# Filter-spectrum normaliser moved inside the transform loop; FFN down projection's split order, tail schedule and tile hand-off reworked

A Trainium2 kernel in raw Bass, reviewed for correctness before it was run.

## The reference

~~~python
import math
import jax
import jax.numpy as jnp
from jax import lax
import numpy as np
import jax, jax.numpy as jnp
D_MODEL = 1024
BATCH = 1
SEQ = 1024
DEPTH = 1
D_MIX = D_MODEL
HEAD_DIM = 64
D_HYENA = D_MIX // 2
D_FOURIER = D_MIX - D_HYENA
N_HYENA_HEADS = D_HYENA // HEAD_DIM
N_FOURIER_GROUPS = D_FOURIER // HEAD_DIM
N_MIX_HEADS = N_HYENA_HEADS + N_FOURIER_GROUPS
D_IN_PROJ = 3 * D_HYENA + D_FOURIER
SHORT_CONV = 3
FILTER_EMB = 33
FILTER_BANDS = (FILTER_EMB - 1) // 2
FILTER_ORDER = 64
N_INNER_MLPS = 2
DECAY_FAST_PCT = 0.3
DECAY_SLOW_PCT = 1.5
DECAY_TARGET = 1e-2
N_GROUPS = 4
EXPERTS_PER_GROUP = 8
N_EXPERTS = N_GROUPS * EXPERTS_PER_GROUP
TOP_K = 2
D_EXPERT = D_MODEL // 2
MOE_BLOCK = 128
EPS = 1e-6
def rmsnorm(x, g):
    xf = x.astype(jnp.float32)
    y = xf * lax.rsqrt(jnp.mean(xf * xf, axis=-1, keepdims=True) + EPS)
    return (y * g.astype(jnp.float32)).astype(x.dtype)
def short_conv_centred(u, w, b):
    L = u.shape[1]
    half = SHORT_CONV // 2
    up = jnp.pad(u, ((0, 0), (half, half), (0, 0)))
    y = b
    for k in range(SHORT_CONV):
        y = y + up[:, k:k + L] * w[k]
    return y
def hyena_filters(L, f_w_in, f_b_in, f_w_mid, f_b_mid, f_freq, f_w_out):
    t = jnp.linspace(0.0, 1.0, L, dtype=jnp.float32)[:, None]
    w = (2.0 * math.pi / L) * jnp.arange(L, dtype=jnp.float32)[:, None]
    f = jnp.linspace(1e-4, FILTER_BANDS - 1, FILTER_BANDS, dtype=jnp.float32)[None, :]
    z = jnp.concatenate([t, jnp.cos(f * w), -jnp.sin(f * w)], axis=-1)
    h = jnp.sin(f_freq[0] * (z @ f_w_in + f_b_in))
    for i in range(N_INNER_MLPS):
        h = jnp.sin(f_freq[i + 1] * (h @ f_w_mid[i] + f_b_mid[i]))
    h = (h @ f_w_out).astype(jnp.float32).reshape(L, 2, D_HYENA)
    max_decay = math.log(DECAY_TARGET) / DECAY_FAST_PCT
    min_decay = math.log(DECAY_TARGET) / DECAY_SLOW_PCT
    deltas = jnp.abs(jnp.linspace(min_decay, max_decay, D_HYENA, dtype=jnp.float32))
    decay = jnp.exp(-t * deltas)
    h = h * decay[:, None, :]
    return h[:, 0], h[:, 1]
def bidirectional_long_conv(u, h_fwd, h_bwd):
    L = u.shape[1]
    k = jnp.concatenate([h_fwd, jnp.zeros_like(h_fwd[:1]), h_bwd[:0:-1]], axis=0)
    k = k / jnp.sum(jnp.abs(k), axis=0, keepdims=True)
    k_f = jnp.fft.rfft(k, n=2 * L, axis=0)
    u_f = jnp.fft.rfft(u, n=2 * L, axis=1)
    return jnp.fft.irfft(u_f * k_f[None], n=2 * L, axis=1)[:, :L]
def hyena_mixer(u, conv_w, conv_b, f_w_in, f_b_in, f_w_mid, f_b_mid, f_freq, f_w_out, f_bias):
    uc = short_conv_centred(u, conv_w, conv_b).astype(jnp.float32)
    x0, x1, v = jnp.split(uc, 3, axis=-1)
    h_fwd, h_bwd = hyena_filters(u.shape[1], f_w_in, f_b_in, f_w_mid, f_b_mid, f_freq, f_w_out)
    z = x1 * v
    z = bidirectional_long_conv(z, h_fwd, h_bwd) + z * f_bias.astype(jnp.float32)
    return x0 * z
def fourier_mixer(u):
    B, L, _ = u.shape
    ug = u.astype(jnp.float32).reshape(B, L, N_FOURIER_GROUPS, HEAD_DIM)
    y = jnp.fft.fftn(ug, axes=(1, 3), norm='ortho').real
    return y.reshape(B, L, D_FOURIER)
def head_rmsnorm(y, g):
    B, L, _ = y.shape
    yh = y.reshape(B, L, N_MIX_HEADS, HEAD_DIM)
    yh = yh * lax.rsqrt(jnp.mean(yh * yh, axis=-1, keepdims=True) + EPS)
    return yh.reshape(B, L, D_MIX) * g.astype(jnp.float32)
def mixer_sublayer(x, norm_g, w_in, conv_w, conv_b, f_w_in, f_b_in, f_w_mid, f_b_mid, f_freq, f_w_out,
                   f_bias, mix_g, w_out):
    h = rmsnorm(x, norm_g)
    proj = h @ w_in
    y_hyena = hyena_mixer(proj[..., :3 * D_HYENA], conv_w, conv_b, f_w_in, f_b_in, f_w_mid, f_b_mid,
                          f_freq, f_w_out, f_bias)
    y_fourier = fourier_mixer(proj[..., 3 * D_HYENA:])
    y = head_rmsnorm(jnp.concatenate([y_hyena, y_fourier], axis=-1), mix_g).astype(x.dtype)
    return x + y @ w_out
def hierarchical_moe(h, w_group, b_group, w_router, b_router, w_gate, w_up, w_down):
    B, L, D = h.shape
    T = B * L
    tok = h.reshape(T, D)
    g_logits = (tok @ w_group).astype(jnp.float32) + b_group.astype(jnp.float32)
    g_sel = jnp.argmax(g_logits, axis=-1)
    p_group = jnp.take_along_axis(jax.nn.softmax(g_logits, axis=-1), g_sel[:, None], axis=-1)[:, 0]
    e_logits = jnp.einsum('td,gde->tge', tok, w_router).astype(jnp.float32) + b_router.astype(jnp.float32)
    e_logits = jnp.take_along_axis(e_logits, g_sel[:, None, None], axis=1)[:, 0]
    top_l, top_i = lax.top_k(e_logits, TOP_K)
    weight = p_group[:, None] * jax.nn.softmax(top_l, axis=-1)
    expert = (g_sel[:, None] * EXPERTS_PER_GROUP + top_i).astype(jnp.int32)
    P = T * TOP_K
    flat_e = expert.reshape(P)
    flat_t = jnp.repeat(jnp.arange(T, dtype=jnp.int32), TOP_K)
    flat_w = weight.reshape(P)
    order = jnp.argsort(flat_e)
    se = flat_e[order]
    counts = jnp.bincount(flat_e, length=N_EXPERTS).astype(jnp.int32)
    starts = jnp.cumsum(counts) - counts
    padded = ((counts + MOE_BLOCK - 1) // MOE_BLOCK) * MOE_BLOCK
    pad_ends = jnp.cumsum(padded)
    pad_starts = pad_ends - padded
    dest = pad_starts[se] + (jnp.arange(P, dtype=jnp.int32) - starts[se])
    n_blocks = -(-P // MOE_BLOCK) + N_EXPERTS
    n_rows = n_blocks * MOE_BLOCK
    row_tok = jnp.zeros((n_rows,), jnp.int32).at[dest].set(flat_t[order])
    row_w = jnp.zeros((n_rows,), jnp.float32).at[dest].set(flat_w[order])
    block_start = jnp.arange(n_blocks, dtype=jnp.int32) * MOE_BLOCK
    block_e = jnp.minimum(jnp.searchsorted(pad_ends, block_start, side='right'), N_EXPERTS - 1)
    def expert_block(args):
        e, rows_tok, rows_w = args
        xb = tok[rows_tok]
        a = xb @ w_gate[e]
        u = xb @ w_up[e]
        y = (jax.nn.silu(a) * u) @ w_down[e]
        return (y * rows_w[:, None].astype(y.dtype)).astype(tok.dtype)
    ys = lax.map(expert_block, (block_e, row_tok.reshape(n_blocks, MOE_BLOCK), row_w.reshape(n_blocks, MOE_BLOCK)))
    out = jnp.zeros((T, D), tok.dtype).at[row_tok].add(ys.reshape(n_rows, D))
    return out.reshape(B, L, D)
def first_inputs(seed: int = 0) -> dict:
    key = jax.random.key(seed)
    ks = jax.random.split(key, 24)
    f32 = jnp.float32
    n = lambda k, shape, s: (jax.random.normal(k, shape, f32) * s)
    return {
        'x': n(ks[0], (BATCH, SEQ, D_MODEL), 1.0),
        'norm1_g': 1.0 + n(ks[1], (DEPTH, D_MODEL), 0.02),
        'w_in': n(ks[2], (DEPTH, D_MODEL, D_IN_PROJ), D_MODEL ** -0.5),
        'conv_w': n(ks[3], (DEPTH, SHORT_CONV, 3 * D_HYENA), SHORT_CONV ** -0.5),
        'conv_b': n(ks[4], (DEPTH, 3 * D_HYENA), 0.02),
        'f_w_in': n(ks[5], (DEPTH, FILTER_EMB, FILTER_ORDER), FILTER_EMB ** -0.5),
        'f_b_in': n(ks[6], (DEPTH, FILTER_ORDER), 0.1),
        'f_w_mid': n(ks[7], (DEPTH, N_INNER_MLPS, FILTER_ORDER, FILTER_ORDER), FILTER_ORDER ** -0.5),
        'f_b_mid': n(ks[8], (DEPTH, N_INNER_MLPS, FILTER_ORDER), 0.1),
        'f_freq': 1.0 + n(ks[9], (DEPTH, N_INNER_MLPS + 1, FILTER_ORDER), 0.1),
        'f_w_out': n(ks[10], (DEPTH, FILTER_ORDER, 2 * D_HYENA), FILTER_ORDER ** -0.5),
        'f_bias': n(ks[11], (DEPTH, D_HYENA), 1.0),
        'mix_g': 1.0 + n(ks[12], (DEPTH, D_MIX), 0.02),
        'w_out': n(ks[13], (DEPTH, D_MIX, D_MODEL), D_MIX ** -0.5),
        'norm2_g': 1.0 + n(ks[14], (DEPTH, D_MODEL), 0.02),
        'w_group': n(ks[15], (DEPTH, D_MODEL, N_GROUPS), D_MODEL ** -0.5),
        'b_group': n(ks[16], (DEPTH, N_GROUPS), 0.01),
        'w_router': n(ks[17], (DEPTH, N_GROUPS, D_MODEL, EXPERTS_PER_GROUP), D_MODEL ** -0.5),
        'b_router': n(ks[18], (DEPTH, N_GROUPS, EXPERTS_PER_GROUP), 0.01),
        'w_gate': n(ks[19], (DEPTH, N_EXPERTS, D_MODEL, D_EXPERT), D_MODEL ** -0.5),
        'w_up': n(ks[20], (DEPTH, N_EXPERTS, D_MODEL, D_EXPERT), D_MODEL ** -0.5),
        'w_down': n(ks[21], (DEPTH, N_EXPERTS, D_EXPERT, D_MODEL), D_EXPERT ** -0.5),
        'final_g': 1.0 + n(ks[22], (D_MODEL,), 0.02),
    }
def first_block(x, norm1_g, w_in, conv_w, conv_b, f_w_in, f_b_in, f_w_mid, f_b_mid, f_freq, f_w_out, f_bias,
              mix_g, w_out, norm2_g, w_group, b_group, w_router, b_router, w_gate, w_up, w_down, final_g):
    for i in range(DEPTH):
        x = mixer_sublayer(x, norm1_g[i], w_in[i], conv_w[i], conv_b[i], f_w_in[i], f_b_in[i], f_w_mid[i],
                           f_b_mid[i], f_freq[i], f_w_out[i], f_bias[i], mix_g[i], w_out[i])
        x = x + hierarchical_moe(rmsnorm(x, norm2_g[i]), w_group[i], b_group[i], w_router[i], b_router[i],
                                 w_gate[i], w_up[i], w_down[i])
    return rmsnorm(x, final_g)
CHUNK = 64
BAND_CHUNKS = 9
ATTN_HEADS = 8
ATTN_WIDTH = ATTN_HEADS * HEAD_DIM
POOL_WINDOWS = (2, 4, 8, 16)
POOL_GROUPS = len(POOL_WINDOWS)
POOL_WIDTH = D_MODEL // 2
POOL_GROUP_DIM = POOL_WIDTH // POOL_GROUPS
MAX_REL_DIST = 256
N_REL = 2 * MAX_REL_DIST + 1
D_FF = 2816
CONV_WIDTH = 3
N_BRANCH = 2
IN_WIDTH = 3 * ATTN_WIDTH + POOL_WIDTH + N_BRANCH * D_MODEL
def rms_norm(x, g):
    xf = x.astype(jnp.float32)
    y = xf * lax.rsqrt(jnp.mean(xf * xf, axis=-1, keepdims=True) + EPS)
    return (y * g.astype(jnp.float32)).astype(x.dtype)
def chunk_band_attention(q, k, v, rel_bias):
    b, s, h, dh = q.shape
    n_chunks = s // CHUNK
    band = BAND_CHUNKS * CHUNK
    lead = (BAND_CHUNKS - 1) * CHUNK
    pad = ((0, 0), (lead, 0), (0, 0), (0, 0))
    k_pad = jnp.pad(k, pad)
    v_pad = jnp.pad(v, pad)
    dist = jnp.arange(CHUNK)[:, None] + lead - jnp.arange(band)[None, :]
    idx = jnp.clip(dist, -MAX_REL_DIST, MAX_REL_DIST) + MAX_REL_DIST
    bias = rel_bias.astype(jnp.float32)[:, idx]
    scale = HEAD_DIM ** -0.5
    key_offsets = jnp.arange(band)
    def one_chunk(c):
        start = c * CHUNK
        q_c = lax.dynamic_slice_in_dim(q, start, CHUNK, axis=1)
        k_c = lax.dynamic_slice_in_dim(k_pad, start, band, axis=1)
        v_c = lax.dynamic_slice_in_dim(v_pad, start, band, axis=1)
        sc = jnp.einsum('bqhd,bkhd->bhqk', q_c, k_c,
                        preferred_element_type=jnp.float32) * scale + bias
        valid = (start - lead + key_offsets) >= 0
        sc = jnp.where(valid[None, None, None, :], sc, -1e30)
        p = jax.nn.softmax(sc, axis=-1).astype(v.dtype)
        return jnp.einsum('bhqk,bkhd->bqhd', p, v_c)
    out = lax.map(one_chunk, jnp.arange(n_chunks))
    return jnp.moveaxis(out, 0, 1).reshape(b, s, h * dh)
def multiscale_pool(u, w_group, scale):
    b, s, c = u.shape
    uf = u.astype(jnp.float32)
    max_w = max(POOL_WINDOWS)
    cs = jnp.pad(jnp.cumsum(uf, axis=1), ((0, 0), (max_w, 0), (0, 0)))
    t = jnp.arange(s)
    outs = []
    for g, w in enumerate(POOL_WINDOWS):
        sl = slice(g * POOL_GROUP_DIM, (g + 1) * POOL_GROUP_DIM)
        win = cs[:, max_w:, sl] - cs[:, max_w - w:max_w - w + s, sl]
        cnt = jnp.minimum(t + 1, w).astype(jnp.float32)[None, :, None]
        outs.append(win / cnt - uf[:, :, sl])
    pooled = jnp.stack(outs, axis=2).astype(u.dtype)
    mixed = jnp.einsum('bsgc,gcd->bsgd', pooled, w_group).reshape(b, s, c)
    return mixed * scale
def conv_gated_ffn(x, w_up, conv_w, conv_b, w_down):
    hu = x @ w_up
    s = hu.shape[1]
    hp = jnp.pad(hu, ((0, 0), (CONV_WIDTH - 1, 0), (0, 0)))
    hc = conv_b + conv_w[CONV_WIDTH - 1] * hu
    for i in range(CONV_WIDTH - 1):
        hc = hc + conv_w[i] * hp[:, i:i + s]
    val, gate = jnp.split(hc, 2, axis=-1)
    return (jax.nn.gelu(gate, approximate=True) * val) @ w_down
def second_inputs(seed: int = 0) -> dict:
    key = jax.random.key(seed)
    ks = jax.random.split(key, 20)
    f32 = jnp.float32
    def nrm(k, shape, s):
        return jax.random.normal(k, shape, f32) * s
    return {
        "x": jax.random.normal(ks[0], (BATCH, SEQ, D_MODEL), f32),
        "norm_mix_pre": 1.0 + nrm(ks[1], (DEPTH, D_MODEL), 0.05),
        "w_in": nrm(ks[2], (DEPTH, D_MODEL, IN_WIDTH), D_MODEL ** -0.5),
        "b_gate": nrm(ks[3], (DEPTH, N_BRANCH * D_MODEL), 0.01),
        "rel_bias": nrm(ks[4], (DEPTH, ATTN_HEADS, N_REL), 0.1),
        "w_attn_out": nrm(ks[5], (DEPTH, ATTN_WIDTH, D_MODEL), ATTN_WIDTH ** -0.5),
        "w_pool_group": nrm(ks[6], (DEPTH, POOL_GROUPS, POOL_GROUP_DIM, POOL_GROUP_DIM), POOL_GROUP_DIM ** -0.5),
        "pool_scale": 1.0 + nrm(ks[7], (DEPTH, POOL_WIDTH), 0.1),
        "w_pool_out": nrm(ks[8], (DEPTH, POOL_WIDTH, D_MODEL), POOL_WIDTH ** -0.5),
        "w_o": nrm(ks[9], (DEPTH, D_MODEL, D_MODEL), D_MODEL ** -0.5),
        "norm_mix_post": 1.0 + nrm(ks[10], (DEPTH, D_MODEL), 0.05),
        "norm_ffn_pre": 1.0 + nrm(ks[11], (DEPTH, D_MODEL), 0.05),
        "w_up": nrm(ks[12], (DEPTH, D_MODEL, 2 * D_FF), D_MODEL ** -0.5),
        "conv_w": nrm(ks[13], (DEPTH, CONV_WIDTH, 2 * D_FF), CONV_WIDTH ** -0.5),
        "conv_b": nrm(ks[14], (DEPTH, 2 * D_FF), 0.01),
        "w_down": nrm(ks[15], (DEPTH, D_FF, D_MODEL), D_FF ** -0.5),
        "norm_ffn_post": 1.0 + nrm(ks[16], (DEPTH, D_MODEL), 0.05),
    }
def second_block(x, norm_mix_pre, w_in, b_gate, rel_bias, w_attn_out, w_pool_group, pool_scale,
              w_pool_out, w_o, norm_mix_post, norm_ffn_pre, w_up, conv_w, conv_b, w_down,
              norm_ffn_post):
    b, s, _ = x.shape
    splits = [ATTN_WIDTH, 2 * ATTN_WIDTH, 3 * ATTN_WIDTH, 3 * ATTN_WIDTH + POOL_WIDTH]
    for l in range(DEPTH):
        h = rms_norm(x, norm_mix_pre[l])
        proj = h @ w_in[l]
        q, k, v, u, gates = jnp.split(proj, splits, axis=-1)
        q = q.reshape(b, s, ATTN_HEADS, HEAD_DIM)
        k = k.reshape(b, s, ATTN_HEADS, HEAD_DIM)
        v = v.reshape(b, s, ATTN_HEADS, HEAD_DIM)
        y_a = chunk_band_attention(q, k, v, rel_bias[l]) @ w_attn_out[l]
        y_b = multiscale_pool(u, w_pool_group[l], pool_scale[l]) @ w_pool_out[l]
        g_a, g_b = jnp.split(jax.nn.sigmoid(gates + b_gate[l]), N_BRANCH, axis=-1)
        mix = (g_a * y_a + g_b * y_b) @ w_o[l]
        x = x + rms_norm(mix, norm_mix_post[l])
        f = conv_gated_ffn(rms_norm(x, norm_ffn_pre[l]), w_up[l], conv_w[l], conv_b[l], w_down[l])
        x = x + rms_norm(f, norm_ffn_post[l])
    return x
def setup_inputs(seed=0):
    out = dict(first_inputs(seed))
    for name, value in second_inputs(seed + 1).items():
        if name != "x":
            out[name + "_2"] = value
    return out
def reference(
    x, norm1_g, w_in, conv_w, conv_b, f_w_in, f_b_in, f_w_mid, f_b_mid, f_freq, f_w_out, f_bias,
    mix_g, w_out, norm2_g, w_group, b_group, w_router, b_router, w_gate, w_up, w_down, final_g,
    norm_mix_pre_2, w_in_2, b_gate_2, rel_bias_2, w_attn_out_2, w_pool_group_2, pool_scale_2,
    w_pool_out_2, w_o_2, norm_mix_post_2, norm_ffn_pre_2, w_up_2, conv_w_2, conv_b_2, w_down_2,
    norm_ffn_post_2,
):
    x = first_block(
        x, norm1_g, w_in, conv_w, conv_b, f_w_in, f_b_in, f_w_mid, f_b_mid, f_freq, f_w_out,
        f_bias, mix_g, w_out, norm2_g, w_group, b_group, w_router, b_router, w_gate, w_up,
        w_down, final_g,
    )
    return second_block(
        x, norm_mix_pre_2, w_in_2, b_gate_2, rel_bias_2, w_attn_out_2, w_pool_group_2,
        pool_scale_2, w_pool_out_2, w_o_2, norm_mix_post_2, norm_ffn_pre_2, w_up_2, conv_w_2,
        conv_b_2, w_down_2, norm_ffn_post_2,
    )
_drawn_inputs = setup_inputs
def setup_inputs(seed=0):
    import zlib
    import numpy as np
    out = dict(_drawn_inputs(seed))
    spreads = {}
    factors = {'f_b_in': 3.695,
     'f_freq': 3.945,
     'b_group': 5.377,
     'b_router': 4.203,
     'b_gate_2': 8.0,
     'rel_bias_2': 6.346,
     'conv_b_2': 6.838}
    for name, (base, spread) in spreads.items():
        noise = np.random.default_rng([zlib.crc32(name.encode()), seed]).standard_normal(out[name].shape)
        drawn = base * np.exp(spread * noise) if base else spread * noise
        out[name] = jnp.asarray(drawn.astype(out[name].dtype))
    for name, factor in factors.items():
        out[name] = (out[name] * factor).astype(out[name].dtype)
    return out
~~~

## The kernel before

This version passed the check below.

Parts that the change does not touch are left out, as marked.

~~~python
from contextlib import ExitStack, contextmanager
import numpy as np
import concourse.bass as bass
from concourse import mybir
ALU = mybir.AluOpType
ACT = mybir.ActivationFunctionType
AX_X = mybir.AxisListType.X
F32 = mybir.dt.float32
I32 = mybir.dt.int32
F32R = mybir.dt.float32r
P = 128
SEQ = 1024
D = 1024
TT = SEQ // P
KT = D // P
BANK = 512
EPS = 1e-6
D_HYENA = 512
HT = D_HYENA // P
HEAD = 64
F_EMB = 33
F_BANDS = (F_EMB - 1) // 2
F_ORDER = 64
HALF = SEQ // 2
JT = HALF // P
TWO_PI = 2.0 * np.pi
GROUPS = 4
PER_GROUP = 8
EXPERTS = GROUPS * PER_GROUP
D_EXPERT = 512
CAP = 88
OVER = 2 * SEQ // (CAP + 1)
FULL_BLOCKS = (SEQ + CAP - 1) // CAP
BLOCKS = EXPERTS + OVER
ROWS = BLOCKS * CAP
NL = GROUPS + EXPERTS
WSLOTS = 3
HEADS = 8
ATT = HEADS * HEAD
CHUNK = 64
BAND = 9 * CHUNK
KEYS = BAND + CHUNK
KEY_TILES = KEYS // P
REL = 256
EXT = P + KEYS - 1
WINDOWS = (2, 4, 8, 16)
D_FF = 2816
FT = D_FF // P
NEG = -1e30
ROUND = 1.5 * 2.0 ** 23
TWO_PI_HIGH = 6.28125
TWO_PI_LOW = TWO_PI - TWO_PI_HIGH
PI_BELOW = 3.1415925
COLS = {}
# ... lines 55 to 60 left out
N_COLS = _at
# ... lines 62 to 65 left out
class Steps:
# ... lines 67 to 69 left out
    def end(self, instruction):
        self.n += 1
        instruction.then_inc(self.sem, 1)
    def wait(self, engine):
        engine.wait_ge(self.sem, self.n)
def product(nc, out, w, x, start, stop):
    (w_high, w_rest), (x_high, x_rest) = w, x
    nc.tensor.matmul(out, w_high, x_high, start=start, stop=False)
# ... lines 78 to 82 left out
class SplitRing:
    def __init__(self, nc, m, mem, name, slots, shape, raw):
        self.nc = nc
        self.raw = raw
        self.high_part = mem.enter_context(nc.sbuf_tensor(f"{name}_high", [P, slots] + shape, F32R))
        self.rest_part = mem.enter_context(nc.sbuf_tensor(f"{name}_rest", [P, slots] + shape, F32R))
# ... lines 89 to 91 left out
        self.used = [m.sem(f"{name}_used{s}") for s in range(slots)]
    def load(self, engine, s, use, source, first=False):
        if not first:
            engine.wait_ge(self.rest_done[s], use)
        engine.dma_start(self.raw[s], source).then_inc(self.raw_in[s], 16)
    def high(self, act, s, use, first=False):
        act.wait_ge(self.raw_in[s], (use + 1) * 16)
        if not first:
            act.wait_ge(self.used[s], use)
        self.nc.scalar.activation(self.high_part[:, s], self.raw[s], ACT.Copy).then_inc(self.high_done[s], 1)
    def rest(self, dve, s, use):
        dve.wait_ge(self.high_done[s], use + 1)
        self.nc.vector.tensor_tensor(self.rest_part[:, s], self.raw[s], self.high_part[:, s].bitcast(F32), ALU.subtract) \
            .then_inc(self.rest_done[s], 1)
    def arrived(self, pe, s, use):
        pe.wait_ge(self.rest_done[s], use + 1)
    def parts(self, s, *at):
        return self.high_part[(slice(None), s) + at], self.rest_part[(slice(None), s) + at]
class WideProduct:
    def __init__(self, nc, m, mem, name, xT, weight, raw, ps):
        def sb(part, shape):
            return mem.enter_context(nc.sbuf_tensor(f"{name}_{part}", shape, F32R))
# ... lines 114 to 121 left out
        self.done = m.sem(f"{name}_tile_done")
    def load(self, engine):
        for k in range(KT):
            if k >= 2:
                engine.wait_ge(self.w_rest, k - 1)
            engine.dma_start(self.raw[k % 2], self.weight[k * P:(k + 1) * P, :]).then_inc(self.raw_in[k % 2], 16)
    def weight_high(self, act, k):
        act.wait_ge(self.raw_in[k % 2], 16 * (k // 2 + 1))
        self.nc.scalar.activation(self.w[0][:, k, :], self.raw[k % 2], ACT.Copy).then_inc(self.w_high, 1)
    def weight_rest(self, dve, k):
        dve.wait_ge(self.w_high, k + 1)
        self.nc.vector.tensor_tensor(self.w[1][:, k, :], self.raw[k % 2], self.w[0][:, k, :].bitcast(F32),
                                     ALU.subtract).then_inc(self.w_rest, 1)
    def tile_high(self, act, t):
        if t >= 2:
            act.wait_ge(self.done, t - 1)
        self.nc.scalar.activation(self.x[0][:, t % 2, :, :], self.xT[:, :, t * P:(t + 1) * P], ACT.Copy) \
            .then_inc(self.x_high, 1)
    def tile_rest(self, dve, t):
        dve.wait_ge(self.x_high, t + 1)
        self.nc.vector.tensor_tensor(self.x[1][:, t % 2, :, :], self.xT[:, :, t * P:(t + 1) * P],
                                     self.x[0][:, t % 2, :, :].bitcast(F32), ALU.subtract).then_inc(self.x_rest, 1)
    def tile_product(self, pe, t, free, count):
        pe.wait_ge(self.x_rest, t + 1)
        if t >= 4:
            pe.wait_ge(free, count)
# ... lines 148 to 155 left out
def filter_spectrum(nc, m, A):
    with ExitStack() as mem:
        def sb(name, shape, dt=F32):
            return mem.enter_context(nc.sbuf_tensor(name, shape, dt))
# ... lines 160 to 176 left out
        ps = mem.enter_context(nc.psum_tensor("filter_ps", [P, 8, BANK], F32))
# ... lines 178 to 217 left out
        def _(pool):
            nc.gpsimd.memset(m.ident[:], 0.0).then_inc(m.consts_set, 1)
            nc.gpsimd.memset(m.ones[:], 1.0).then_inc(m.consts_set, 1)
            pool.wait_ge(m.consts_set, 2)
            nc.gpsimd.affine_select(out=m.ident[:], in_=m.ident[:], compare_op=ALU.not_equal, fill=1.0, base=0,
                                    pattern=[[-1, P]], channel_multiplier=1).then_inc(m.consts_set, 1)
            nc.gpsimd.memset(size[:], 0.0).then_inc(size_step, 1)
            for n in range(2 * JT):
                pool.wait_ge(abs_done, n + 1)
                for way in range(2):
                    pool.wait_ge(size_step, 2 * n + way + 1)
                    nc.gpsimd.tensor_tensor(size[:], size[:], sizes[:, n % 2, way, :], ALU.add).then_inc(size_step, 1)
        @block.tensor
        def _(pe):
            pe.wait_ge(w_in, 7 * 16)
            for layer in range(3):
                if layer:
                    pe.wait_ge(mlp_act, layer)
                for n in range(2):
                    at = n * F_ORDER
                    if layer == 0:
                        w, data = f_w_in[at:at + F_EMB, :], pos[at:at + F_EMB, :]
                    else:
                        w, data = f_w_mid[at:at + F_ORDER, layer - 1, :], hid[at:at + F_ORDER, (layer - 1) % 2, :]
                    last = nc.tensor.matmul(ps[at:at + F_ORDER, 0, :], w, data, start=True, stop=True)
                last.then_inc(mlp_mm, 1)
            pe.wait_ge(mlp_act, 3)
            pe.wait_ge(out_in, 32)
            for n in range(2 * JT):
                par, a = n // JT, n % JT
                if n >= 2:
                    pe.wait_ge(taps_read, n - 1)
                half, within = a // (JT // 2), a % (JT // 2)
                rows = slice(half * F_ORDER, (half + 1) * F_ORDER)
                for way in range(2):
                    last = nc.tensor.matmul(ps[:, 2 + 2 * (n % 2) + way, :],
                                            hid[rows, 0, 2 * P * within + par:2 * P * (within + 1):2],
                                            f_w_out[rows, way * BANK:(way + 1) * BANK], start=True, stop=True)
                last.then_inc(taps_mm, 1)
            pe.wait_ge(size_step, 2 * 2 * JT + 1)
            pe.wait_ge(m.consts_set, 3)
            for c in range(HT):
                last = nc.tensor.matmul(ps[:, 6, c:c + 1], size[:, c * P:(c + 1) * P], m.ones[:, 0:1],
                                        start=True, stop=True)
            last.then_inc(norm_mm, 1)
            pe.wait_ge(lags_done, 2 * JT)
            pe.wait_ge(norm_done, 1)
            for g in range(4):
                if g >= 2:
                    pe.wait_ge(spec_done if g % 2 else even_kept, 1)
                data = lag_sum if g < 2 else lag_dif
                for a in range(JT):
                    n = g * JT + a
                    pe.wait_ge(tab_in[n % 4], 16 * (n // 4 + 1))
                    for f in range(JT):
                        last = nc.tensor.matmul(ps[:, 4 * (g % 2) + f, :], table[:, n % 4, f * P:(f + 1) * P],
                                                data[:, g % 2, a, :], start=(a == 0), stop=(a == JT - 1))
                    last.then_inc(tab_used, 1)
        @block.scalar
        def _(act):
            for layer in range(3):
                act.wait_ge(mlp_arg, layer + 1)
                nc.scalar.activation(hid[:, layer % 2, :], arg[:], ACT.Sin).then_inc(mlp_act, 1)
            for n in range(2 * JT):
                act.wait_ge(taps_set, n + 1)
                if n >= 2:
                    act.wait_ge(size_step, 2 * (n - 1) + 1)
                nc.scalar.activation(sizes[:, n % 2, :, :], taps[:, n % 2, :, :], ACT.Abs).then_inc(abs_done, 1)
            for g in (0, 2):
                act.wait_ge(tab_used, (g + 1) * JT)
                if g:
                    act.wait_ge(spec_done, 1)
                nc.scalar.activation(even_part[:], ps[:, 0:4, :], ACT.Copy).then_inc(even_kept, 1)
        @block.vector
        def _(dve):
# ... lines 293 to 312 left out
            for n in range(2 * JT):
# ... lines 314 to 326 left out
                nc.vector.tensor_tensor(lag_dif[:, par, a, :], taps[:, n % 2, 0, :], taps[:, n % 2, 1, :],
                                        ALU.subtract).then_inc(lags_done, 1)
            dve.wait_ge(norm_mm, 1)
            nc.vector.reciprocal(m.inv_size[:], ps[:, 6, 0:HT]).then_inc(norm_done, 1)
            for trig in range(2):
                dve.wait_ge(even_kept, trig + 1)
# ... lines 333 to 336 left out
def norm_to_T(nc, m, name, hT, gamma=None, gamma_row=None, rows_out=None, x_ready=None, res_out=None,
# ... lines 338 to 340 left out
    with ExitStack() as mem:
        def sb(part, shape, dt=F32):
            return mem.enter_context(nc.sbuf_tensor(f"{name}_{part}", shape, dt))
# ... lines 344 to 352 left out
        ps = mem.enter_context(nc.psum_tensor(f"{name}_ps", [P, 2, KT, P], F32))
# ... lines 354 to 442 left out
        def _(pe):
            for t in range(TT):
                pe.wait_ge(scaled_done, t + 1)
                if t >= 2:
                    pe.wait_ge(full_done if split else out_done, t - 1)
                for k in range(KT):
                    last = nc.tensor.transpose(ps[:, t % 2, k, :], scaled[:, t % 2, k * P:(k + 1) * P], m.ident[:])
# ... lines 450 to 482 left out
def project_first(nc, m, A, hT, ring):
    with ExitStack() as mem:
        sem = m.sem
        S = 2
        COUNT = 4 * HT
        conv = m.res[:, S:S + 2, :]
        zero = m.res[0:CAP, S + 2, :]
        ps = mem.enter_context(nc.psum_tensor("proj_ps", [P, 4, 2, BANK], F32))
# ... lines 491 to 512 left out
        def _(pe):
            def channel_tile(s, q, use, free):
# ... lines 515 to 517 left out
                for half in range(2):
                    cols = slice(half * BANK, (half + 1) * BANK)
                    for k in range(KT):
                        last = product(nc, ps[:, q, half, :], ring.parts(s, k), (hT[0][:, k, cols], hT[1][:, k, cols]),
                                       start=(k == 0), stop=(k == KT - 1))
                last.then_inc(ring.used[s], 1)
            for q in range(4):
                channel_tile(q % S, q, q // S, None)
# ... lines 526 to 529 left out
        def _(act):
            for c in range(COUNT):
                act.wait_ge(ring.used[c % S], c // S + 1)
                if c + S < COUNT:
                    ring.high(act, c % S, c // S + 1)
# ... lines 535 to 541 left out
        def _(dve):
            for c in range(COUNT):
                if c + S < COUNT:
                    ring.rest(dve, c % S, c // S + 1)
                dve.wait_ge(ring.used[c % S], c // S + 1)
                raw = ps[:, c % 4, :, :].rearrange("p h c -> p (h c)")
                if c >= 3 * HT:
# ... lines 549 to 564 left out
def transform_mixes(nc, m, A):
    with ExitStack() as mem:
        def sb(name, shape, dt=F32):
            return mem.enter_context(nc.sbuf_tensor(name, shape, dt))
        sem = m.sem
        SLOTS = 4
        pair = sb("pair", [P, 2 * P])
        znat = sb("znat", [P, 2 * JT, D_HYENA])
        U = sb("U", [P, 2, 2, JT, BANK])
# ... lines 574 to 576 left out
        ps = mem.enter_context(nc.psum_tensor("mix_ps", [P, 8, BANK], F32))
# ... lines 578 to 592 left out
        FWD, DFT, BACK = 0, 4 * JT, 8 * JT
        N_TILES = 12 * JT
# ... lines 595 to 614 left out
        def _(pe):
            def arrived(n):
                pe.wait_ge(tab_in[n % SLOTS], 16 * (n // SLOTS + 1))
            def channel_transform(par):
# ... lines 619 to 635 left out
            for g in range(4):
                if g < 2:
                    pe.wait_ge(z_kept, 2 * JT)
                else:
                    pe.wait_ge(u_done if g % 2 else even_kept, 1)
                for a in range(JT):
                    n = FWD + g * JT + a
# ... lines 643 to 648 left out
            for par in range(2):
                pe.wait_ge(u_done if par else even_kept, 2)
                channel_transform(par)
                pe.wait_ge(chan_kept, (par + 1) * JT)
# ... lines 653 to 661 left out
            for par in range(2):
                pe.wait_ge(four_done if par else four_even, 1)
                for k in range(2 * JT):
                    trig, f = k // JT, k % JT
# ... lines 666 to 674 left out
        def _(act):
            for n in range(2 * JT):
                act.wait_ge(z_turned, n + 1)
                nc.scalar.activation(znat[:, n, :], ps[:, n % 4, :], ACT.Copy).then_inc(z_kept, 1)
            for trig in range(2):
                act.wait_ge(tab_used, FWD + (2 * trig + 1) * JT)
                if trig:
                    act.wait_ge(u_done, 1)
                nc.scalar.activation(even_part[:], ps[:, 0:4, :], ACT.Copy).then_inc(even_kept, 1)
            for par in range(2):
                for a in range(JT):
# ... lines 686 to 690 left out
                    nc.scalar.activation(chan[:, a, :, :].rearrange("p (b c) n -> p b (c n)", b=2), ps[:, b:b + 2, :],
                                         ACT.Copy).then_inc(chan_kept, 1)
                if par == 0:
                    act.wait_ge(tab_used, DFT + 2 * JT)
                    act.wait_ge(u_done, 2)
                    nc.scalar.activation(even_part[:], ps[:, 0:4, :], ACT.Copy).then_inc(four_even, 1)
        @block.gpsimd
        def _(pool):
# ... lines 699 to 746 left out
def head_norm_project(nc, m, A):
    with ExitStack() as mem:
        def sb(name, shape, dt=F32):
            return mem.enter_context(nc.sbuf_tensor(name, shape, dt))
        sem = m.sem
        NH = D // HEAD
# ... lines 753 to 760 left out
        ps = mem.enter_context(nc.psum_tensor("w_out_ps", [P, 4, 2, BANK], F32))
# ... lines 762 to 787 left out
        def _(pe):
            pe.wait_ge(tables_in, 32)
            for c in range(KT):
                pe.wait_ge(odd_squared if c % 2 else even_squared, c // 2 + 1)
                for half in range(2):
                    last = nc.tensor.matmul(ps[0:NH, 0, half, :], pick[:, c, :],
# ... lines 794 to 811 left out
        def _(act):
# ... lines 813 to 818 left out
            act.wait_ge(tables_in, 32)
            nc.scalar.activation(spread_r[:], spread[:], ACT.Copy).then_inc(spread_done, 1)
            act.wait_ge(mean_mm, KT)
            nc.scalar.activation(rstd.rearrange("p (h c) -> p h c", h=2), ps[0:NH, 0, :, :], ACT.Sqrt,
                                 bias=m.eps[0:NH, :]).then_inc(rms_done, 1)
            act.wait_ge(rstd_done, 1)
            nc.scalar.activation(rstd_high[:], rstd, ACT.Copy).then_inc(rstd_done, 1)
            act.wait_ge(normed, KT)
            for t in range(TT):
# ... lines 828 to 851 left out
def first_mixer(nc, m, A):
    with nc.sbuf_tensor("K", [P, 2, 2, JT, BANK], F32) as m.K:
        filter_spectrum(nc, m, A)
        with nc.sbuf_tensor("mixT", [P, KT, SEQ], F32) as m.mixT:
            with nc.sbuf_tensor("zT", [P, HT, SEQ], F32) as m.zT:
                with nc.sbuf_tensor("hT1_high", [P, KT, SEQ], F32R) as high, \
                        nc.sbuf_tensor("hT1_rest", [P, KT, SEQ], F32R) as rest, ExitStack() as mem:
# ... lines 859 to 864 left out
class Router:
    def __init__(self, nc, m, mem):
        def sb(name, shape, dt=F32):
            return mem.enter_context(nc.sbuf_tensor(name, shape, dt))
# ... lines 869 to 877 left out
        self.ps = mem.enter_context(nc.psum_tensor("route_ps", [P, 2, BANK], F32))
# ... lines 879 to 893 left out
class ExpertWeights:
# ... lines 895 to 899 left out
    def add_place(self, nc, mem):
        s = len(self.gate)
        self.gate.append(mem.enter_context(nc.sbuf_tensor(f"w_gate_sb{s}", [P, KT, D_EXPERT], F32)))
        self.up.append(mem.enter_context(nc.sbuf_tensor(f"w_up_sb{s}", [P, KT, D_EXPERT], F32)))
        self.down.append(mem.enter_context(nc.sbuf_tensor(f"w_down_sb{s}", [P, D_EXPERT // P, D], F32)))
    def load(self, engine, A, s, e, used=None):
        for i, (w, name, arrived) in enumerate(((self.gate, "w_gate", self.gate_in), (self.up, "w_up", self.up_in),
                                                (self.down, "w_down", self.down_in))):
            if used is not None:
                engine.wait_ge(*used[i])
            engine.dma_start(w[s][:], A[name][0, bass.ds(e, 1)].rearrange("o (k p) n -> p (o k) n", p=P)) \
                .then_inc(arrived[s], 16)
def route(nc, m, A, router, weights):
    with ExitStack() as mem:
        def sb(name, shape, dt=F32):
            return mem.enter_context(nc.sbuf_tensor(name, shape, dt))
# ... lines 916 to 931 left out
        M = sb("M", [P, 2, TT, EXPERTS])
# ... lines 933 to 1090 left out
def experts(nc, m, A, weights):
    with ExitStack() as mem:
        def sb(name, shape, dt=F32):
            return mem.enter_context(nc.sbuf_tensor(name, shape, dt))
        sem = m.sem
        S = WSLOTS
        FE = D_EXPERT // P
# ... lines 1098 to 1103 left out
        ps_x = mem.enter_context(nc.psum_tensor("x_ps", [P, KT, P], F32))
        ps_h = mem.enter_context(nc.psum_tensor("h_ps", [P, 2, FE, P], F32))
        ps_y = mem.enter_context(nc.psum_tensor("y_ps", [P, 2, BANK], F32))
# ... lines 1107 to 1121 left out
        ROUNDS, REST = EXPERTS // S, EXPERTS % S
        LAST = EXPERTS - 1
        OVER_SLOT = REST
# ... lines 1125 to 1242 left out
        def _(dve):
            def x_out(b, first=False):
# ... lines 1245 to 1247 left out
                nc.vector.tensor_copy(xT[:], ps_x[:, :, 0:CAP]).then_inc(xT_done, 1)
            def hidden(b, first=False):
                dve.wait_ge(up_mm, b + 1)
                dve.wait_ge(act_done, b + 1)
# ... lines 1252 to 1274 left out
def combine(nc, m, A):
    with ExitStack() as mem:
        def sb(name, shape, dt=F32):
            return mem.enter_context(nc.sbuf_tensor(name, shape, dt))
        sem = m.sem
        BUF = 6
# ... lines 1281 to 1338 left out
def mixture(nc, m, A):
    with ExitStack() as mem:
        m.pair_w = mem.enter_context(nc.sbuf_tensor("pair_w", [P, 2, TT], F32))
        m.pair_row = mem.enter_context(nc.sbuf_tensor("pair_row", [P, 2, TT], I32))
        m.over_table = mem.enter_context(nc.sbuf_tensor("over_table", [1, OVER + 1], I32))
        m.row_ids = mem.enter_context(nc.sbuf_tensor("row_ids", [CAP, BLOCKS], I32))
        m.hn_dram = nc.dram_tensor("normed_rows", (SEQ, D), F32).ap()
        with ExitStack() as places:
# ... lines 1347 to 1353 left out
            with nc.sbuf_tensor("hT2", [P, KT, SEQ], F32) as hT:
# ... lines 1355 to 1363 left out
def project_second(nc, m, A, hT, ring):
    with ExitStack() as mem:
        sem = m.sem
        S = 2
        PAD = max(WINDOWS)
        LONG = PAD + SEQ
# ... lines 1370 to 1372 left out
        w_g = mem.enter_context(nc.sbuf_tensor("pool_group_w", [P, HT, P], F32))
        edge = mem.enter_context(nc.sbuf_tensor("pool_edge", [P, len(WINDOWS), PAD], F32))
        pooled = m.attT
        ps = mem.enter_context(nc.psum_tensor("qkvu_ps", [P, 4, 2, BANK], F32))
# ... lines 1377 to 1385 left out
        J = {job: j for j, job in enumerate(jobs)}
# ... lines 1387 to 1389 left out
        NW = len(tiles) + KT // 2
# ... lines 1391 to 1410 left out
        def _(pe):
            for j, (kind, c) in enumerate(jobs):
# ... lines 1413 to 1425 left out
                for half in range(2):
                    cols = slice(half * BANK, (half + 1) * BANK)
                    for k in range(KT):
                        last = product(nc, ps[:, j % 4, half, :], ring.parts(n % S, k),
                                       (hT[0][:, k, cols], hT[1][:, k, cols]), start=(k == 0), stop=(k == KT - 1))
                last.then_inc(ring.used[n % S], 1)
            pe.wait_ge(job_out, len(jobs))
            for kk in range(KT // 2):
                n = len(tiles) + kk
                ring.arrived(pe, n % S, n // S)
                for t in range(TT):
                    here = slice(t * P, (t + 1) * P)
                    for i in range(2):
# ... lines 1439 to 1441 left out
                        last = product(nc, ps[:, t // 2, t % 2, :], (hT[0][:, k, here], hT[1][:, k, here]), w,
                                       start=(k == 0), stop=(k == KT - 1))
                last.then_inc(ring.used[n % S], 1)
        def job_done(engine, j):
            kind, c = jobs[j]
            if kind == "g":
                engine.wait_ge(job_mm, c + 1)
            else:
                n = ring_n[kind, c]
                engine.wait_ge(ring.used[n % S], n // S + 1)
        @block.scalar
        def _(act):
            split = S
            for j, (kind, c) in enumerate(jobs):
# ... lines 1456 to 1469 left out
                if out is not None:
                    nc.scalar.activation(out.rearrange("p (h c) -> p h c", h=2), ps[:, j % 4, :, :], ACT.Copy,
                                         scale=HEAD ** -0.5 if kind == "q" else 1.0).then_inc(job_out, 1)
            while split < NW:
                ring.high(act, split % S, split // S)
                split += 1
            n = NW - 1
            act.wait_ge(ring.used[n % S], n // S + 1)
            for t in range(TT):
                last = nc.scalar.activation(m.v[:, t, :], ps[:, t // 2, t % 2, :], ACT.Copy)
# ... lines 1480 to 1522 left out
WINDOW_STEPS = [sum(i + 2 for i in range(g + 1)) for g in range(HT)]
def band_attention(nc, m, A):
    with ExitStack() as mem:
        def sb(name, shape, dt=F32):
            return mem.enter_context(nc.sbuf_tensor(name, shape, dt))
# ... lines 1528 to 1537 left out
        ps_s = mem.enter_context(nc.psum_tensor("score_ps", [P, 2, 2 * BANK], F32))
        ps_p = mem.enter_context(nc.psum_tensor("prob_ps", [P, 2 * BANK], F32))
        ps_o = mem.enter_context(nc.psum_tensor("att_ps", [P, BANK], F32))
        ps_t = mem.enter_context(nc.psum_tensor("attT_ps", [P, BANK], F32))
# ... lines 1542 to 1555 left out
        ITEMS = [(i, h) for i in reversed(range(TT)) for h in range(HEADS)]
        N = len(ITEMS)
# ... lines 1558 to 1571 left out
        def _(pe):
            def scores(n):
# ... lines 1574 to 1584 left out
                last.then_inc(score_mm, 1)
            def turn(n):
                i, h = ITEMS[n]
                pe.wait_ge(exp_done, n + 1)
# ... lines 1589 to 1680 left out
def gated_mix(nc, m, A, hT):
    with ExitStack() as mem:
        sem = m.sem
        S = 2
        place = [m.res[:, i, :] for i in range(TT)]
        ring = SplitRing(nc, m, mem, "gates_w", S, [KT, P], [place[s].rearrange("p (k c) -> p k c", k=KT) for s in range(S)])
        w_out = mem.enter_context(nc.sbuf_tensor("branches_w", [P, 2, S, HT, P], F32))
        gate = [place[2 + s] for s in range(S)]
        part = [place[4 + s] for s in range(S)]
        ps_g = mem.enter_context(nc.psum_tensor("gates_ps", [P, S, 2, BANK], F32))
        ps_y = mem.enter_context(nc.psum_tensor("branches_ps", [P, S, 2, BANK], F32))
# ... lines 1692 to 1715 left out
        def _(pe):
            def feature_tile(d, odd, use, first=False):
                for s in range(S):
# ... lines 1719 to 1721 left out
                    for half in range(2):
                        cols = slice(half * BANK, (half + 1) * BANK)
                        for k in range(KT):
                            last = product(nc, ps_g[:, s, half, :], ring.parts(s, k), (hT[0][:, k, cols], hT[1][:, k, cols]),
                                           start=(k == 0), stop=(k == KT - 1))
                    last.then_inc(ring.used[s], 1)
                for s, data in enumerate((m.attT, m.poolT)):
                    pe.wait_ge(w_in[s][odd], (use + 1) * 16)
# ... lines 1730 to 1743 left out
        def _(act):
            at, _ = COLS["b_gate_2"]
            def sigmoid(d, first=False, last=False):
                for s in range(S):
                    act.wait_ge(ring.used[s], d + 1)
                    if not last:
                        ring.high(act, s, d + 1)
# ... lines 1751 to 1783 left out
class PostNorm:
    def __init__(self, nc, m, mem, name):
        def sb(part, shape):
            return mem.enter_context(nc.sbuf_tensor(f"{name}_{part}", shape, F32))
# ... lines 1788 to 1808 left out
    def vector_part(self, nc, dve, m, t, ps):
# ... lines 1810 to 1815 left out
        nc.vector.scalar_tensor_tensor(out=self.scaled[:, t % 2, :].rearrange("p (h c) -> p h c", h=2), in0=ps,
                                       scalar=self.rstd[:, t:t + 1],
                                       in1=self.gamma[:].rearrange("p (h c) -> p h c", h=2),
                                       op0=ALU.mult, op1=ALU.mult).then_inc(self.left_psum, 1)
        dve.wait_ge(self.left_psum, t + 1)
        nc.vector.tensor_tensor(m.res[:, t, :], m.res[:, t, :], self.scaled[:, t % 2, :], ALU.add) \
            .then_inc(self.added, 1)
def mix_output(nc, m, A, raw):
    with ExitStack() as mem:
        norm = PostNorm(nc, m, mem, "mix_post")
        ps = mem.enter_context(nc.psum_tensor("w_o_ps", [P, 4, 2, BANK], F32))
# ... lines 1827 to 1829 left out
        def _(sp):
            wide.load(sp)
            sp.dma_start(norm.gamma[:], A["norm_mix_post_2"].to_broadcast([P, D])).then_inc(norm.gamma_in, 16)
            sp.dma_start(m.res[:], m.res_dram.rearrange("(t p) d -> p t d", p=P)).then_inc(norm.res_in, 16)
        @block.tensor
        def _(pe):
# ... lines 1836 to 1862 left out
def ffn_up(nc, m, A, hT, prodT, ring):
    with ExitStack() as mem:
        sem = m.sem
        S = 2
        gates = m.res[:, S:2 * S, :]
        ps = mem.enter_context(nc.psum_tensor("up_ps", [P, 2, S, 2, BANK], F32))
# ... lines 1869 to 1884 left out
        def _(pe):
            def tile(f, odd, first=False):
                for s in range(S):
# ... lines 1888 to 1890 left out
                    for half in range(2):
                        cols = slice(half * BANK, (half + 1) * BANK)
                        for k in range(KT):
                            last = product(nc, ps[:, odd, s, half, :], ring.parts(s, k),
                                           (hT[0][:, k, cols], hT[1][:, k, cols]), start=(k == 0), stop=(k == KT - 1))
                    last.then_inc(ring.used[s], 1)
            for f in range(2):
                tile(f, f, first=True)
# ... lines 1899 to 1902 left out
        def _(act):
            def tile(f, odd, first=False, last=False):
                for s in range(S):
                    act.wait_ge(ring.used[s], f + 1)
                    if not last:
                        ring.high(act, s, f + 1)
# ... lines 1909 to 1937 left out
                            scalar=m.params[:, bass.ds(f + (taps_at + (2 * (2 - back) + s) * FT), 1)],
                            in1=into, op0=ALU.mult, op1=ALU.add).then_inc(done[s], 1)
                dve.wait_ge(gelu, f + 1)
                value = tile_of(f, odd, 0)
                nc.vector.tensor_tensor(value, value, gates[:, odd, :], ALU.mult).then_inc(prod, 1)
            with dve.Fori(0, FT // 2 - 1) as i:
                for odd in range(2):
                    tile(i * 2 + odd, odd)
            tile(FT - 2, 0)
            tile(FT - 1, 1, last=True)
def ffn_down(nc, m, A, prodT):
    with ExitStack() as mem:
        sem = m.sem
        S = 3
        QUAD = 4
        N = 2 * FT
        raw = mem.enter_context(nc.sbuf_tensor("w_down_raw", [P, S, D], F32))
        ring = SplitRing(nc, m, mem, "w_down_2", S, [D], [raw[:, s, :] for s in range(S)])
        x_high = mem.enter_context(nc.sbuf_tensor("prod_high", [P, S, QUAD * P], F32R))
        x_rest = mem.enter_context(nc.sbuf_tensor("prod_rest", [P, S, QUAD * P], F32R))
        norm = PostNorm(nc, m, mem, "ffn_post")
        ps = mem.enter_context(nc.psum_tensor("down_ps", [P, QUAD, 2, BANK], F32))
        x_high_done = sem("prod_high_done")
        x_rest_done = sem("prod_rest_done")
        stored = sem("stored")
        block = mem.enter_context(nc.Block())
        def hidden(n):
            return prodT[:, n % FT, n // FT * QUAD * P:(n // FT + 1) * QUAD * P]
        @block.sync
        def _(sp):
            for n in range(N):
                f = n % FT
                ring.load(sp, n % S, n // S, A["w_down_2"][0, f * P:(f + 1) * P, :], first=(n < S))
                if n == S:
                    sp.dma_start(norm.gamma[:], A["norm_ffn_post_2"].to_broadcast([P, D])).then_inc(norm.gamma_in, 16)
                    sp.dma_start(m.res[:], m.res_dram.rearrange("(t p) d -> p t d", p=P)).then_inc(norm.res_in, 16)
            for t in range(TT):
                sp.wait_ge(norm.added, t + 1)
                sp.dma_start(A["out"][0, t * P:(t + 1) * P, :], m.res[:, t, :]).then_inc(stored, 16)
            sp.wait_ge(stored, 16 * TT)
        @block.tensor
        def _(pe):
            for n in range(N):
                turn, f, s = n // FT, n % FT, n % S
                ring.arrived(pe, s, n // S)
                pe.wait_ge(x_rest_done, n + 1)
                for q in range(QUAD):
                    if turn and f == 0:
                        pe.wait_ge(norm.left_psum, q + 1)
                    here = slice(q * P, (q + 1) * P)
                    for half in range(2):
                        last = product(nc, ps[:, q, half, :], (x_high[:, s, here], x_rest[:, s, here]),
                                       ring.parts(s, slice(half * BANK, (half + 1) * BANK)),
                                       start=(f == 0), stop=(f == FT - 1))
                last.then_inc(ring.used[s], 1)
        def quad_done(engine, turn):
            n = (turn + 1) * FT - 1
            engine.wait_ge(ring.used[n % S], n // S + 1)
        @block.scalar
        def _(act):
            for n in range(N):
                ring.high(act, n % S, n // S, first=(n < S))
                nc.scalar.activation(x_high[:, n % S, :], hidden(n), ACT.Copy).then_inc(x_high_done, 1)
                if n == FT + S - 1:
                    quad_done(act, 0)
                    for t in range(QUAD):
                        norm.scalar_part(nc, act, m, t, ps[:, t, :, :])
            quad_done(act, 1)
            for t in range(QUAD, TT):
                norm.scalar_part(nc, act, m, t, ps[:, t % QUAD, :, :])
        @block.vector
        def _(dve):
            for n in range(N):
                ring.rest(dve, n % S, n // S)
                dve.wait_ge(x_high_done, n + 1)
                nc.vector.tensor_tensor(x_rest[:, n % S, :], hidden(n), x_high[:, n % S, :].bitcast(F32), ALU.subtract) \
                    .then_inc(x_rest_done, 1)
                if n == FT + S - 1:
                    for t in range(QUAD):
                        norm.vector_part(nc, dve, m, t, ps[:, t, :, :])
            for t in range(QUAD, TT):
                norm.vector_part(nc, dve, m, t, ps[:, t % QUAD, :, :])
def second_block(nc, m, A):
    m.res_dram = nc.dram_tensor("residual", (SEQ, D), F32).ap()
    m.bias_rows = nc.dram_tensor("bias_rows", (HEADS, P, EXT), F32).ap()
    m.bias_copied = m.sem("bias_copied")
    with ExitStack() as mem:
        m.mixT = mem.enter_context(nc.sbuf_tensor("mixT2", [P, KT, SEQ], F32))
        with ExitStack() as mem2:
            def sb(name, shape, dt=F32):
                return mem2.enter_context(nc.sbuf_tensor(name, shape, dt))
            m.attT = sb("attT", [P, HT, SEQ])
            m.poolT = sb("poolT", [P, HT, SEQ])
            hT = sb("hT3_high", [P, KT, SEQ], F32R), sb("hT3_rest", [P, KT, SEQ], F32R)
            m.qT = m.mixT[:, 0:HT, :]
            m.kT = m.mixT[:, HT:2 * HT, :]
            with nc.sbuf_tensor("v", [P, TT, ATT], F32) as m.v:
                with ExitStack() as mem3:
                    ring = qkvu_ring(nc, m, mem3)
                    sources = [A["w_in_2"][0].rearrange("(k p) n -> p k n", p=P)[:, :, at:at + P]
                               for at in (3 * ATT, 3 * ATT + P)]
                    def copy_bias(sp):
# ... lines 2040 to 2046 left out
        with nc.sbuf_tensor("w_o_raw", [P, 2, D], F32) as raw:
            mix_output(nc, m, A, [raw[:, i, :] for i in range(2)])
    with nc.sbuf_tensor("prodT", [P, FT, SEQ], F32) as prodT:
        with nc.sbuf_tensor("hT4_high", [P, KT, SEQ], F32R) as high, nc.sbuf_tensor("hT4_rest", [P, KT, SEQ], F32R) as rest, \
# ... lines 2051 to 2065 left out
class Shared:
    def __init__(self, nc, ctx):
        def sb(name, shape, dt=F32):
            return ctx.enter_context(nc.sbuf_tensor(name, shape, dt))
# ... lines 2070 to 2077 left out
        self.y_dram = nc.dram_tensor("expert_rows", (ROWS, D), F32).ap()
# ... lines 2079 to 2082 left out
    def section(self, nc):
        whole, made = self.sem, []
        def sem(name):
            made.append(nc.alloc_semaphore(name))
# ... lines 2087 to 2151 left out
def kernel(**inputs):
# ... lines 2153 to 2156 left out
    for name, a in _laid_out(inputs).items():
        arrays[f"in_{name}_dram"] = a
        A[name] = nc.dram_tensor(f"in_{name}_dram", a.shape, mybir.dt.from_np(a.dtype), kind="ExternalInput").ap()
    A["out"] = nc.dram_tensor("out_0_dram", (1, SEQ, D), F32, kind="ExternalOutput").ap()
# ... lines 2161 to 2164 left out
~~~

## The change

The filter section no longer holds the first group of transform products behind the tap-size sum. The ones-matmul and its reciprocal now sit between group 0 and group 1, just before bank 6 is needed. In the down projection the activation splits run ahead of the weight splits, so they need not wait for the weight DMA. The last three contraction steps are walked tile by tile with a new per-tile semaphore, so the closing norms and stores overlap the remaining matmuls.

~~~diff
--- before.py
+++ after.py
@@ -253,17 +253,18 @@
                     last = nc.tensor.matmul(ps[:, 2 + 2 * (n % 2) + way, :],
                                             hid[rows, 0, 2 * P * within + par:2 * P * (within + 1):2],
                                             f_w_out[rows, way * BANK:(way + 1) * BANK], start=True, stop=True)
                 last.then_inc(taps_mm, 1)
-            pe.wait_ge(size_step, 2 * 2 * JT + 1)
-            pe.wait_ge(m.consts_set, 3)
-            for c in range(HT):
-                last = nc.tensor.matmul(ps[:, 6, c:c + 1], size[:, c * P:(c + 1) * P], m.ones[:, 0:1],
-                                        start=True, stop=True)
-            last.then_inc(norm_mm, 1)
             pe.wait_ge(lags_done, 2 * JT)
-            pe.wait_ge(norm_done, 1)
             for g in range(4):
+                if g == 1:
+                    pe.wait_ge(size_step, 2 * 2 * JT + 1)
+                    pe.wait_ge(m.consts_set, 3)
+                    for c in range(HT):
+                        last = nc.tensor.matmul(ps[:, 6, c:c + 1], size[:, c * P:(c + 1) * P], m.ones[:, 0:1],
+                                                start=True, stop=True)
+                    last.then_inc(norm_mm, 1)
+                    pe.wait_ge(norm_done, 1)
                 if g >= 2:
                     pe.wait_ge(spec_done if g % 2 else even_kept, 1)
                 data = lag_sum if g < 2 else lag_dif
                 for a in range(JT):
@@ -1958,8 +1959,9 @@
         norm = PostNorm(nc, m, mem, "ffn_post")
         ps = mem.enter_context(nc.psum_tensor("down_ps", [P, QUAD, 2, BANK], F32))
         x_high_done = sem("prod_high_done")
         x_rest_done = sem("prod_rest_done")
+        tile_mm = sem("down_tile_mm")
         stored = sem("stored")
         block = mem.enter_context(nc.Block())
         def hidden(n):
             return prodT[:, n % FT, n // FT * QUAD * P:(n // FT + 1) * QUAD * P]
@@ -1976,43 +1978,61 @@
                 sp.dma_start(A["out"][0, t * P:(t + 1) * P, :], m.res[:, t, :]).then_inc(stored, 16)
             sp.wait_ge(stored, 16 * TT)
         @block.tensor
         def _(pe):
-            for n in range(N):
+            def ready(n):
+                ring.arrived(pe, n % S, n // S)
+                pe.wait_ge(x_rest_done, n + 1)
+            def products(n, q):
                 turn, f, s = n // FT, n % FT, n % S
-                ring.arrived(pe, s, n // S)
-                pe.wait_ge(x_rest_done, n + 1)
+                if turn and f == 0:
+                    pe.wait_ge(norm.left_psum, q + 1)
+                here = slice(q * P, (q + 1) * P)
+                for half in range(2):
+                    last = product(nc, ps[:, q, half, :], (x_high[:, s, here], x_rest[:, s, here]),
+                                   ring.parts(s, slice(half * BANK, (half + 1) * BANK)),
+                                   start=(f == 0), stop=(f == FT - 1))
+                if q == QUAD - 1:
+                    last.then_inc(ring.used[s], 1)
+                elif f == FT - 1:
+                    last.then_inc(tile_mm, 1)
+            for n in range(N - S):
+                ready(n)
                 for q in range(QUAD):
-                    if turn and f == 0:
-                        pe.wait_ge(norm.left_psum, q + 1)
-                    here = slice(q * P, (q + 1) * P)
-                    for half in range(2):
-                        last = product(nc, ps[:, q, half, :], (x_high[:, s, here], x_rest[:, s, here]),
-                                       ring.parts(s, slice(half * BANK, (half + 1) * BANK)),
-                                       start=(f == 0), stop=(f == FT - 1))
-                last.then_inc(ring.used[s], 1)
-        def quad_done(engine, turn):
-            n = (turn + 1) * FT - 1
-            engine.wait_ge(ring.used[n % S], n // S + 1)
+                    products(n, q)
+            for q in range(QUAD):
+                for n in range(N - S, N):
+                    if q == 0:
+                        ready(n)
+                    products(n, q)
+        def tile_done(engine, t):
+            turn, q = t // QUAD, t % QUAD
+            if q < QUAD - 1:
+                engine.wait_ge(tile_mm, turn * (QUAD - 1) + q + 1)
+            else:
+                n = (turn + 1) * FT - 1
+                engine.wait_ge(ring.used[n % S], n // S + 1)
         @block.scalar
         def _(act):
             for n in range(N):
+                if n >= S:
+                    act.wait_ge(ring.used[n % S], n // S)
+                nc.scalar.activation(x_high[:, n % S, :], hidden(n), ACT.Copy).then_inc(x_high_done, 1)
                 ring.high(act, n % S, n // S, first=(n < S))
-                nc.scalar.activation(x_high[:, n % S, :], hidden(n), ACT.Copy).then_inc(x_high_done, 1)
                 if n == FT + S - 1:
-                    quad_done(act, 0)
                     for t in range(QUAD):
+                        tile_done(act, t)
                         norm.scalar_part(nc, act, m, t, ps[:, t, :, :])
-            quad_done(act, 1)
             for t in range(QUAD, TT):
+                tile_done(act, t)
                 norm.scalar_part(nc, act, m, t, ps[:, t % QUAD, :, :])
         @block.vector
         def _(dve):
             for n in range(N):
-                ring.rest(dve, n % S, n // S)
                 dve.wait_ge(x_high_done, n + 1)
                 nc.vector.tensor_tensor(x_rest[:, n % S, :], hidden(n), x_high[:, n % S, :].bitcast(F32), ALU.subtract) \
                     .then_inc(x_rest_done, 1)
+                ring.rest(dve, n % S, n // S)
                 if n == FT + S - 1:
                     for t in range(QUAD):
                         norm.vector_part(nc, dve, m, t, ps[:, t, :, :])
             for t in range(QUAD, TT):
~~~

## The check

The check is the build for the chip, then a run in the instruction-level simulator with its race detector on. The run must end, and the outputs must be finite and agree with the reference within bounds. The ways it can end:

A. it passes
B. a data race: two accesses to the same memory (SBUF, PSUM or DRAM) that nothing orders, a PSUM bank conflict among them
C. a semaphore race: a wait that different increments can meet, or an increment or clear that is not ordered with a wait and can change what the wait sees
D. deadlock or hang: instructions wait on each other for ever, whether the build finds the cycle, the simulator stops, or the run times out
E. NaN or inf turns up in an output or on the way
F. wrong values: finite, but they differ from the reference by more than the check allows
G. a read of memory that was never written or still holds another tile's data, or an access out of bounds
H. the build refuses the kernel: no space, an operand or instruction that the hardware rules do not allow, or a check of the builder such as low-precision accumulation
I. the chip stops the program with an error

## The review, before the run

**x_high and x_rest reuse (`ffn_down`).** This carries the most risk, because the split no longer follows `ring.high`, whose wait on `used` protected it.
- ACT now has its own `act.wait_ge(ring.used[n % S], n // S)` for n >= 3. That count is reached only when PE has finished step n-3 with all four q.
- DVE writes `x_rest` after `x_high_done >= n + 1`. ACT raised that after the `used` wait, so PE's reads of slot n-3 are ordered transitively.
- DVE's own read of the old `x_high` is ordered through `x_rest_done`, PE and `used`.
- For n < 3 the slots are fresh. `hidden(n)` comes from the previous section, and neither version has a wait inside this section on the DVE writes that made it.

**Weight ring.** `load` still waits for `rest_done`. `high` waits for `raw_in` and `used`. `rest` waits for `high_done`. Swapping the order within one step breaks none of these.

**Tail.** N = 44 and S = 3, so the main loop covers n = 0..40 and the tail 41, 42, 43 in slots 2, 0, 1.
- The three steps hold three distinct slots. No step after 43 needs one back.
- `ready(43)` needs the split of 43, hence `used[1] >= 14`. Step 40 (use 13) gives that before the tail starts, so there is no cycle.
- Each bank pair 2q, 2q+1 still sees f in order 19, 20, 21. `stop` falls on f = 21, and `start` only on f = 0.

**Semaphore counts.**
- `tile_mm` rises for q = 0..2 at n = 21 and n = 43, giving 3 and then 6. The waits are `turn * 3 + q + 1`, that is 1..3 and 4..6.
- q = 3 raises `used` instead. Tile 3 waits for `used[0] >= 8` (n = 21) and tile 7 for `used[1] >= 15` (n = 43). Slot 1 serves 1, 4, ..., 43, which is 15 steps.
- PE is the only producer, and the Trainium skill's TensorE page says matmuls complete in program order. No wait can be met by the wrong increment.

**Turn change.** ACT reaches the norms at n = 24 after `used[0] >= 8`, so n = 21 is complete. PE stops at n = 22 on `left_psum`, which DVE raises after its split of 24. That split needs raw data gated only on the rest of 21. Nothing waits in a circle.

**PSUM in the tail.** ACT reads banks 2q, 2q+1 after `tile_mm` while PE writes later tiles in other banks. DVE's norm part uses ACT's statistics. The PSUM page's rule of separate banks for overlapping engines is kept.

**Filter section.**
- Group 0 writes banks 0–3. Taps used banks 2–5, and `lags_done >= 8` follows the DVE work that consumed them. The MLP's bank 0 was read earlier still.
- The normaliser writes bank 6, untouched until group 1. `norm_done` holds group 1 until the reciprocal has read it. ACT may be copying banks 0–3 meanwhile, which are different banks.
- DVE waits for `norm_mm` before `even_kept`. PE raises `norm_mm` after group 0 and depends only on Pool and constants. The `size_step` target is 1 + 2·8 = 17, met by 1 memset and 16 adds, which need only `abs_done`.
- Tables 0–3 feed group 0. Later loads follow `tab_used`, so moving the normaliser creates no cycle.

**Shapes, dtypes, uninitialised reads.** Operands and slices are those of the passing version. `last` is local to `products`, and each final matmul carries one increment. One semaphore is added.

**Least trusted place.** ACT can now write `even_part` before Pool has finished reading `sizes`. The old PE wait on `size_step` used to order the two. This would race only if the buffers shared memory. Their declarations are not shown, but `even_part[:]` is written like an ordinary tensor. Next is the unseen `PostNorm.scalar_part`, whose order of calls is unchanged.

Chances: A 0.91, B 0.04, C 0.01, D 0.02, E 0.003, F 0.007, G 0.005, H 0.004, I 0.001.

Forecast: A.

## The result

The version passed the check.

## Which parts matter

Each of these was run through the same check:

- the change without its part at lines 257 to 266 (from `pe.wait_ge(size_step, 2 * 2 * JT + 1)`) of the kernel before: passed the check

## Why

The full version passed. It also passed with the filter-section part left out, so the down-projection rework passes without that part. The filter part by itself was not run, and no run removed a single wait. What follows about each slip is read from the code and not run.

**Split slots `x_high` and `x_rest`.** ACT now splits the activations before it calls `ring.high`, so the `used` wait inside `ring.high` comes too late to protect `x_high`. The change adds `act.wait_ge(ring.used[n % S], n // S)` in front of the write. For n >= 3 that count is reached only after PE has finished all four tiles of step n-3. DVE's write to `x_rest` follows `dve.wait_ge(x_high_done, n + 1)`, so it inherits the same order. Without the new wait, ACT could write a slot that PE was still reading, which would be a data race.

**Length of the regrouped tail.** N is 44 and S is 3, so the tail holds steps 41, 42 and 43 in slots 2, 0 and 1. In PE's code order, step 40 raises `used[1]` for the 14th time in the main loop, and `ready(43)` stands later. The split of step 43 waits for exactly that 14th increment.

If the tail began at step 40, PE's stream would hold `ready(43)` in the q = 0 pass and step 40's `used` increment in the q = 3 pass. PE would wait at the earlier place for a split that ACT withholds until the later one, and the kernel would hang.

**Tile hand-off counts.** `tile_mm` rises for q = 0, 1, 2 at f = 21, so it reaches 3 in the first turn and 6 in the second. The waits `turn * (QUAD - 1) + q + 1` ask for 1 to 3 and then 4 to 6. Tiles 3 and 7 use `ring.used` instead: `used[0] >= 8` at step 21 and `used[1] >= 15` at step 43. A factor of `QUAD` in place of `QUAD - 1` would ask for 5 to 7 in the second turn, and a count of 7 never comes.

**Accumulation.** Each bank still receives f = 19, 20, 21 in that order. `start` is set only at f = 0, and each (q, half) pair has its own bank. The regrouping therefore does not change the order of additions within a bank.

**Turn change.** In PE's code order, step 21 ends before the `left_psum` waits of step 22. ACT reaches its norms after splitting step 24, which needs `used[0] >= 8` from step 21. DVE's split of step 24 needs nothing from step 22. The printed code shows no cycle.

**Filter section.** Group 0 writes banks 0 to 3, group 1 writes banks 4 to 7, and the normaliser writes bank 6. The normaliser stands before group 1, and `pe.wait_ge(norm_done, 1)` holds group 1 until the reciprocal has read bank 6. `size_step` reaches 1 + 2·8 = 17, the value waited for.

Had `norm_done` stayed ahead of the loop, PE would stand at it with the `norm_mm` increment later in its own stream. DVE waits for `norm_mm` before it can raise `norm_done`, so neither would move.

**What stays open.** The declarations of `sizes` and `even_part`, the table loads, most of `product`, `PostNorm.scalar_part` and the start of `PostNorm.vector_part` are left out above. The passing run covers them, but the order inside them cannot be quoted.

## On a chip

No chip run is shown, so the time saved by the new overlap and the accuracy of the split float32r products on silicon stay open. The Trainium skill's page "PSUM — Partial Sum Buffer" says different engines may use different banks at the same time without collision, and by the code the tail keeps ACT on finished bank pairs while PE writes later ones. What DVE waits for in `PostNorm.vector_part` is left out above; the passing run covers it.

## The review in hindsight

The forecast was right. The deciding step was to notice that moving the split ahead of `ring.high` removed its protection, and then to find the replacement: "ACT now has its own `act.wait_ge(ring.used[n % S], n // S)` for n >= 3." The second was the slot arithmetic of the tail, where the review showed that step 40 frees slot 1 before the tail begins.

One statement is too narrow. The review says that PE "raises `norm_mm` after group 0 and depends only on Pool and constants". Since the normaliser now stands behind group 0, `norm_mm` also depends on `lags_done` and on the table waits `tab_in`. This does no harm: DVE's `lags_done` increments precede `dve.wait_ge(norm_mm, 1)` in its stream, and the review treats the tables in its next sentences.

The doubt about `even_part` and `sizes` was fairly placed, because the old PE wait on `size_step` did order those accesses and their declarations are left out. The pass with the race detector on answers it for this kernel.

## What to carry to other kernels

When an operation moves ahead of a helper call, list the waits inside that helper and check that each one the operation relied on is restated before it. When a loop over ring slots is regrouped so that a slot's release moves to the end of the group, the group may hold at most as many steps as there are slots; count the release needed by its last step. When a matmul and the wait on its consumer move together, check that the producer's increment still stands before the wait in the same engine's stream and that the bank is free for the whole interval.
